# A change to a kernel

A Trainium2 kernel in Tile. Each change is traced through the code before it is run; then its result is given, and at the end why.

## The inputs

From the reference program:

~~~python
D_MODEL = 1024
BATCH = 1
SEQ = 512
DEPTH = 1
MEM_LEN = 256
SSD_HEADS = 16
SSD_HEAD_DIM = 64
SSD_INNER = SSD_HEADS * SSD_HEAD_DIM
SSD_GROUPS = 2
SSD_HEADS_PER_GROUP = SSD_HEADS // SSD_GROUPS
SSD_STATE = 128
SSD_CONV = 4
SSD_CONV_DIM = SSD_INNER + 2 * SSD_GROUPS * SSD_STATE
SSD_CHUNK = 128
RET_HEADS = 8
RET_QK_DIM = 64
RET_V_DIM = 128
RET_QK = RET_HEADS * RET_QK_DIM
RET_INNER = RET_HEADS * RET_V_DIM
RET_CHUNK = 128
ROPE_BASE = 10000.0
MIX_WIDTH = SSD_INNER + RET_INNER
IN_SIZES = (SSD_INNER, SSD_CONV_DIM, SSD_HEADS, RET_QK, RET_QK, RET_INNER, RET_INNER)
IN_COLS = SSD_INNER + SSD_CONV_DIM + SSD_HEADS + 2 * RET_QK + 2 * RET_INNER
XATTN_HEADS = 4
XATTN_HEAD_DIM = D_MODEL // XATTN_HEADS
D_FF = 2752
FFN_CONV = 3
ALPHA = (2.0 * DEPTH) ** 0.25
BETA = (8.0 * DEPTH) ** -0.25
EPS = 1e-5
kernel_name = "hybrid_ssd_retention_deepnorm_layer"
_first_inputs = setup_inputs
_narrow_inputs = setup_inputs
~~~

The reference program's inputs, by name, type and shape:

~~~text
x: float32 [1, 512, 1024]
mem: float32 [1, 256, 1024]
w_in: float32 [1, 1024, 5648]
ssd_conv_w: float32 [1, 4, 1536]
ssd_conv_b: float32 [1, 1536]
ssd_dt_bias: float32 [1, 16]
ssd_a_log: float32 [1, 16]
ssd_d: float32 [1, 16]
ssd_norm_w: float32 [1, 1024]
ret_gn_w: float32 [1, 1024]
ret_gn_b: float32 [1, 1024]
w_mix_out: float32 [1, 2048, 1024]
ln1_g: float32 [1, 1024]
ln1_b: float32 [1, 1024]
w_xq: float32 [1, 1024, 1024]
w_xk: float32 [1, 1024, 1024]
w_xv: float32 [1, 1024, 1024]
w_xo: float32 [1, 1024, 1024]
ln2_g: float32 [1, 1024]
ln2_b: float32 [1, 1024]
w_ffn_up: float32 [1, 1024, 5504]
b_ffn_up: float32 [1, 5504]
ffn_conv_w: float32 [1, 3, 5504]
ffn_conv_b: float32 [1, 5504]
w_ffn_down: float32 [1, 2752, 1024]
ln3_g: float32 [1, 1024]
ln3_b: float32 [1, 1024]
~~~

## The kernel

This version passes the check below. Parts that the changes do not touch are left out, as marked.

~~~python
from contextlib import ExitStack
import concourse.bass as bass
import concourse.tile as tile
from concourse import mybir
from concourse._compat import with_exitstack
F32 = mybir.dt.float32
F32R = mybir.dt.float32r
AF = mybir.ActivationFunctionType
ALU = mybir.AluOpType
AX = mybir.AxisListType
P = 128
T = 512
NT = 4
D = 1024
KD = 8
EPS = 1e-5
ALPHA = 2.0 ** 0.25
NH = 16
RH = 8
# ... lines 20 to 26 stand in the diff
C_KDEC = C_SIN + 128
# ... lines 28 to 34 stand in the diff
def tile_layer(ctx, tc, wst, wdt, xt, xn, memt, rows, small_row, par, cst, mdec, out):
# ... lines 36 to 42 stand in the diff
    mm = ctx.enter_context(tc.tile_pool(name="mm", bufs=4, space=PS))
    ps = ctx.enter_context(tc.tile_pool(name="ps", bufs=4, space=PS))
    uid = [0]
    def nm(s):
        uid[0] += 1
        return f"{s}_{uid[0]}"
    def bank(pool=ps):
        return pool.tile([P, 512], F32, tag="b", name=nm("b"))
    def t2(dt=F32):
        return tmp.tile([P, 512], dt, tag="t2", name=nm("t2"))
# ... lines 53 to 59 stand in the diff
    tt, stt, ts = nc.vector.tensor_tensor, nc.vector.scalar_tensor_tensor, nc.vector.tensor_scalar
    gtt = nc.gpsimd.tensor_tensor
    mmul = nc.tensor.matmul
    def f(t):
        return t.bitcast(F32)
    class Stream:
        def __init__(self):
            self.n = 0
# ... lines 68 to 80 stand in the diff
            while self.n < self.total and self.n <= self.i + LOOK:
                self.push()
            h, l = self.q.pop(0)
            self.i += 1
            return h.rearrange("p (k f) -> p k f", k=n), l.rearrange("p (k f) -> p k f", k=n)
    W = Stream()
    def split_ps(src, h, l):
        nc.scalar.copy(out=h, in_=src)
        tt(out=l, in0=src, in1=f(h), op=sub)
    xT = [slot("x", [P, 4, T], F32R, 4) for _ in range(4)]
# ... lines 91 to 103 stand in the diff
    nc.scalar.dma_start(out=cs, in_=cst)
    ident = cs[:, C_ID:C_ID + P]
# ... lines 106 to 113 stand in the diff
    nc.vector.memset(epst, EPS)
    mhalf = cpool.tile([P, 8], F32, name="mhalf")
    nc.vector.memset(mhalf, -0.5)
    def bcast_row(src):
        r = slot("row", [P, 1024], F32, 2)
        nc.gpsimd.dma_start(out=r, in_=src.partition_broadcast(P))
        return r
    def rsqrt_eps(o, v, n):
        gtt(out=o, in0=v, in1=epst[:, :n], op=add)
        gtt(out=o, in0=o, in1=mhalf[:, :n], op=ALU.pow)
    def mm3(o, a, b, start, stop):
        mmul(o, lhsT=a[0], rhs=b[0], start=start, stop=False)
        mmul(o, lhsT=a[0], rhs=b[1], start=False, stop=False)
        mmul(o, lhsT=a[1], rhs=b[0], start=False, stop=stop)
    def feat_tile(src, n, o=None):
        wh, wl = W.get(8)
        if o is None:
            o = bank(mm)[:, :n]
        for k in range(KD):
            mm3(o, (wh[:, k, :], wl[:, k, :]), src(k), k == 0, k == KD - 1)
        return o
    def tok_half(lhs, nk, nt):
        bs = [bank(mm) for _ in range(nt)]
        for kp in range(0, nk, 2):
            wh, wl = W.get(2)
            for t in range(nt):
                for k in (kp, kp + 1):
                    a = lhs(k, t)
                    if a is None:
                        continue
                    mm3(bs[t], a, (wh[:a[0].shape[0], k - kp, :], wl[:a[0].shape[0], k - kp, :]),
                        k == 0, k == nk - 1 or lhs(k + 1, t) is None)
        return bs
# ... lines 147 to 189 stand in the diff
    nc.scalar.copy(out=wdh, in_=wdv)
    tt(out=wdl, in0=wdv, in1=f(wdh), op=sub)
    b = bank()
    for t in range(NT):
        for k in range(KD):
            mm3(b[:, t * 16:(t + 1) * 16], x_lhs(k, t), (wdh[:, k, :], wdl[:, k, :]), k == 0, k == KD - 1)
    def s64(name):
        return cpool.tile([P, 64], F32, name=name)
    def hb(ap16):
        return ap16.unsqueeze(1).to_broadcast([P, NT, 16])
    def v4(t):
        return t.rearrange("p (c h) -> p c h", c=NT)
    du, de, dn = s64("du"), s64("de"), s64("dn")
    tt(out=v4(du), in0=v4(b[:, :64]), in1=hb(srow[:, 0:16]), op=add)
    ts(out=dn, in0=du, scalar1=-1.0, scalar2=None, op0=mult)
    tt(out=dn, in0=dn, in1=du, op=ALU.min)
    nc.scalar.activation(out=de, in_=dn, func=AF.Exp)
    d1, d2, d3 = s64("d1"), s64("d2"), s64("d3")
    ts(out=d1, in0=de, scalar1=2.0, scalar2=None, op0=add)
    nc.vector.reciprocal(out=d1, in_=d1)
    tt(out=d1, in0=d1, in1=de, op=mult)
    tt(out=d2, in0=d1, in1=d1, op=mult)
    ts(out=d3, in0=d2, scalar1=2.0 / 17, scalar2=2.0 / 15, op0=mult, op1=add)
    for j in (13, 11, 9, 7, 5, 3, 1):
        tt(out=d3, in0=d3, in1=d2, op=mult)
        ts(out=d3, in0=d3, scalar1=2.0 / j, scalar2=None, op0=add)
    tt(out=d3, in0=d3, in1=d1, op=mult)
    dt = s64("dt")
# ... lines 218 to 247 stand in the diff
        for g in range(2):
            mmul(b[:, g * P:(g + 1) * P], lhsT=BT[:, g, tok], rhs=CT[:, g, tok], start=True, stop=True)
        cbm = t2()
        tt(out=cbm[:, :256].rearrange("p (g l) -> p g l", g=2),
           in0=b[:, :256].rearrange("p (g l) -> p g l", g=2),
           in1=triU.unsqueeze(1).to_broadcast([P, 2, P]), op=mult)
# ... lines 254 to 271 stand in the diff
                h = 4 * q + j
                mmul(yb[:, (h % 8) * 64:(h % 8 + 1) * 64], lhsT=es[:, j * P:(j + 1) * P],
                     rhs=xdt[:, h * 64:(h + 1) * 64], start=True, stop=True)
            if q % 2 == 1:
                tt(out=Xc[:, g * 512:(g + 1) * 512], in0=Xc[:, g * 512:(g + 1) * 512], in1=yb, op=add)
        if c > 0:
            for g in range(2):
                b = bank()
                mmul(b, lhsT=CT[:, g, tok], rhs=H[:, g * 512:(g + 1) * 512], start=True, stop=True)
                o = t2()
                tt(out=hv(o, 8), in0=hv(b, 8), in1=col(ev[:, 0, :], c, 8 * g, 8), op=mult)
                gtt(out=Xc[:, g * 512:(g + 1) * 512], in0=Xc[:, g * 512:(g + 1) * 512], in1=o, op=add)
        if c < NT - 1:
            gtt(out=hv(xdt), in0=hv(xdt), in1=col(ev[:, 1, :], c), op=mult)
            for g in range(2):
                b = bank()
                Hg = H[:, g * 512:(g + 1) * 512]
                mmul(b, lhsT=Btm[:, c, g * P:(g + 1) * P], rhs=xdt[:, g * 512:(g + 1) * 512], start=True, stop=True)
                if c == 0:
                    nc.scalar.copy(out=Hg, in_=b)
# ... lines 292 to 339 stand in the diff
            if scale is None:
# ... lines 341 to 432 stand in the diff
        st = stat(12)
        for n in range(2):
            nc.vector.bn_stats(out=st[:, 6 * n:6 * n + 6], in_=a[:, n * 512:(n + 1) * 512])
        mv = stat(2)
        nc.vector.bn_aggr(out=mv, in_=st.rearrange("p (a b) -> p a b", a=2))
        rs = stat(1)
        rsqrt_eps(rs, mv[:, 1:2], 1)
        stt(out=a, in0=a, scalar=mv[:, 0:1], in1=g_, op0=sub, op1=mult)
        stt(out=a, in0=a, scalar=rs, in1=b_, op0=mult, op1=add)
        if dst is None:
            nc.sync.dma_start(out=out[t * P:(t + 1) * P, :], in_=a)
            return
        for g in range(2):
            b = bank()
            for j in range(4):
                nc.tensor.transpose(b[:, j * P:(j + 1) * P], a[:, (4 * g + j) * P:(4 * g + j + 1) * P], ident)
            split_ps(b.rearrange("p (j t) -> p j t", j=4), dst[g][:, :, t * P:(t + 1) * P],
                     dst[2 + g][:, :, t * P:(t + 1) * P])
    lnrow = {}
    lnrow[0] = (bcast_row(rows[1:2, :]), bcast_row(rows[2:3, :]))
    xT = [slot("x", [P, 4, T], F32R, 4) for _ in range(4)]
    for t in range(NT):
# ... lines 455 to 461 stand in the diff
        nc.scalar.copy(out=h, in_=rv)
        tt(out=l, in0=rv, in1=f(h), op=sub)
        memk.append((h, l))
    def mk(k):
        return memk[k // 4][0][:, k % 4, :], memk[k // 4][1][:, k % 4, :]
    def m_lhs(k, t):
        h, l = mk(k)
        return h[:, t * P:(t + 1) * P], l[:, t * P:(t + 1) * P]
    KM = []
    for h in range(XH):
        b = bank(mm)
        for j in range(2):
            feat_tile(mk, 256, b[:, j * 256:(j + 1) * 256])
# ... lines 475 to 482 stand in the diff
    OT = [None] * 8
    def x_head(h):
# ... lines 485 to 491 stand in the diff
        pm = t2(), t2()
        for tp in range(2):
            b = bank()
            for i in range(2):
                t = 2 * tp + i
                for j in range(2):
                    mm3(b[:, i * 256:(i + 1) * 256],
                        (xq[j][:, 0, t * P:(t + 1) * P], xq[j][:, 1, t * P:(t + 1) * P]),
                        (KM[h][:, 0, j, :], KM[h][:, 1, j, :]), j == 0, j == 1)
            mx, nmx, sums = stat(2), stat(2), stat(2)
            nc.vector.reduce_max(out=mx, in_=b.rearrange("p (i m) -> p i m", i=2), axis=AX.X)
            ts(out=nmx, in0=mx, scalar1=-XSCALE, scalar2=None, op0=mult)
            for i in range(2):
                nc.scalar.activation(out=pm[tp][:, i * 256:(i + 1) * 256], in_=b[:, i * 256:(i + 1) * 256],
                                     func=AF.Exp, bias=nmx[:, i:i + 1], scale=XSCALE, accum_out=sums[:, i:i + 1])
            nc.vector.reciprocal(out=sums, in_=sums)
            for i in range(2):
                ts(out=pm[tp][:, i * 256:(i + 1) * 256], in0=pm[tp][:, i * 256:(i + 1) * 256],
                   scalar1=sums[:, i:i + 1], scalar2=None, op0=mult)
        for m in range(2):
            b = bank()
            for t in range(NT):
                o = (t % 2) * 256 + m * P
                nc.tensor.transpose(b[:, t * P:(t + 1) * P], pm[t // 2][:, o:o + P], ident)
            split_ps(b, pT[2 * m], pT[2 * m + 1])
        for j in range(2):
            d0 = h * 256 + j * P
            b = bank()
# ... lines 520 to 524 left out
    lnrow[1] = (bcast_row(rows[3:4, :]), bcast_row(rows[4:5, :]))
    for h in range(XH):
        x_head(h)
    for n in range(2):
        into_acc(tok_half(tok2(lambda k: OT[k]), 6, NT), n, ALPHA)
    for n in range(2):
        into_acc(tok_half(tok2(lambda k: OT[6 + k]), 2, NT), n)
    xT = [slot("x", [P, 4, T], F32R, 4) for _ in range(4)]
    for t in range(NT):
        norm(1, t, xT)
    lnrow[2] = (bcast_row(rows[5:6, :]), bcast_row(rows[6:7, :]))
    ffp = pr[:, P_FF:P_FF + 5 * NFF].rearrange("p (i j) -> p i j", j=5)
    cw = [cpool.tile([P, NFF], F32, name=f"cw{i}") for i in range(3)]
    tt(out=cw[1], in0=ffp[:, :, 0], in1=ffp[:, :, 4], op=mult)
    tt(out=cw[2], in0=ffp[:, :, 1], in1=ffp[:, :, 4], op=mult)
    tt(out=cw[2], in0=cw[2], in1=cw[1], op=add)
    tt(out=cw[0], in0=ffp[:, :, 2], in1=ffp[:, :, 4], op=mult)
    tt(out=cw[0], in0=cw[0], in1=cw[2], op=add)
    tt(out=cw[0], in0=cw[0], in1=ffp[:, :, 3], op=add)
    fix = cpool.tile([P, NFF, 2], F32, name="fix")
    nc.vector.tensor_copy(out=fix[:, :, 0], in_=cw[2])
    nc.vector.tensor_copy(out=fix[:, :, 1], in_=cw[1])
    def ff_conv(i):
        u = feat_tile(xk, T)
        c = t2()
        nc.scalar.activation(out=c, in_=u, func=AF.Identity, bias=cw[0][:, i:i + 1], scale=ffp[:, i, 2:3])
        for d in (1, 2):
# ... lines 552 to 562 stand in the diff
            cu = ff_conv(2 * j + 1)
            n = P
        else:
            ca = ff_conv(42)
            cu = t2()
            nc.scalar.copy(out=cu[:64, :], in_=ca[64:, :])
            nc.scalar.activation(out=ca[:64, :], in_=ca[:64, :], func=AF.Silu)
            n = 64
        tt(out=ca[:n, :], in0=ca[:n, :], in1=cu[:n, :], op=mult)
        nc.scalar.copy(out=hd[:n, 0, :], in_=ca[:n, :])
        tt(out=hd[:n, 1, :], in0=ca[:n, :], in1=f(hd[:n, 0, :]), op=sub)
        return hd
    first = True
    for j0, j1 in ((0, 8), (8, 16), (16, 22)):
# ... lines 577 to 582 left out
        for n in range(2):
            into_acc(tok_half(lhs, j1 - j0, NT), n, ALPHA if first else None)
        first = False
    for t in range(NT):
        norm(2, t, None)
def _feat(w, cols):
    import numpy as np
    w = w[:, cols]
    n = w.shape[1] // P
    return np.ascontiguousarray(w.reshape(KD, P, n, P).transpose(2, 1, 0, 3)).reshape(n, P, 1024)
def _tok(w, rows, cols):
    import numpy as np
    w = w[rows][:, cols]
    k = w.shape[0] // 256
    n = w.shape[1] // 512
    return np.ascontiguousarray(w.reshape(k, 2, P, n, 512).transpose(3, 0, 2, 1, 4)).reshape(n * k, P, 1024)
def _consts():
    import numpy as np
    f32 = np.float32
    i = np.arange(P)
    cst = np.zeros((P, C_W), f32)
    cst[:, C_ID:C_ID + P] = i[:, None] == i[None, :]
    cst[:, C_TRI:C_TRI + P] = i[:, None] <= i[None, :]
    cst[:, C_STR:C_STR + P] = i[:, None] > i[None, :]
    cst[:, C_ONE:C_ONE + P] = 1.0
    freqs = (f32(1.0) / (f32(10000.0) ** np.linspace(0.0, 1.0, 32, dtype=f32))).astype(f32)
    ang = (np.arange(T, dtype=f32)[:, None] * freqs[None, :]).astype(f32).astype(np.float64)
    cst[:, C_COS:C_COS + 128] = np.cos(ang).reshape(NT, P, 32).transpose(1, 0, 2).reshape(P, 128)
    cst[:, C_SIN:C_SIN + 128] = np.sin(ang).reshape(NT, P, 32).transpose(1, 0, 2).reshape(P, 128)
    lg = np.log1p(-np.exp2(-5.0 - np.arange(RH)))
    cst[:, C_KDEC:C_KDEC + 8] = 0.125 * np.exp((127 - i)[:, None] * lg)
    cst[:, C_G:C_G + 8] = np.exp((i + 1)[:, None] * lg)
    cst[:, C_G2:C_G2 + 8] = np.exp(2 * (i + 1)[:, None] * lg)
# ... lines 616 to 621 stand in the diff
    import numpy as np
    f32 = np.float32
    a = {k: np.asarray(v) for k, v in a.items()}
    wi, wo = a["w_in"][0], a["w_mix_out"][0]
# ... lines 626 to 639 stand in the diff
    g.append(_tok(a["w_xo"][0], slice(0, 768), every))
    g.append(_tok(a["w_xo"][0], slice(768, 1024), every))
    ug = []
    fcols = []
    for j in range(21):
        fcols.append(np.arange(P * j, P * j + P))
        fcols.append(np.arange(2752 + P * j, 2752 + P * j + P))
    fcols.append(np.concatenate([np.arange(2688, 2752), np.arange(5440, 5504)]))
    upg = _feat(up, np.concatenate(fcols))
    dnp = np.concatenate([dn, np.zeros((64, 1024), f32)], 0)
    g.append(upg[0:16])
    g.append(_tok(dnp, slice(0, 1024), every))
    g.append(upg[16:32])
    g.append(_tok(dnp, slice(1024, 2048), every))
    g.append(upg[32:])
    g.append(_tok(dnp, slice(2048, 2816), every))
    wst = np.concatenate(g, 0)
    par = np.zeros((P, P_W), f32)
    cw, cb = a["ssd_conv_w"][0], a["ssd_conv_b"][0]
    for i in range(12):
        for j in range(4):
            par[:, P_CONV + 5 * i + j] = cw[j, P * i:P * i + P]
        par[:, P_CONV + 5 * i + 4] = cb[P * i:P * i + P]
    par[:, P_GNW:P_GNW + 8] = a["ret_gn_w"][0].reshape(8, P).T
    par[:, P_GNB:P_GNB + 8] = a["ret_gn_b"][0].reshape(8, P).T
    fw = a["ffn_conv_w"][0]
    for i, cols in enumerate(fcols):
# ... lines 667 to 670 left out
    rows = np.concatenate([a[n] for n in ("ssd_norm_w", "ln1_g", "ln1_b", "ln2_g", "ln2_b", "ln3_g", "ln3_b")], 0)
    srow = np.concatenate([a[n] for n in ("ssd_dt_bias", "ssd_a_log", "ssd_d")], 1)
    x, mem = a["x"][0], a["mem"][0]
    cst, md = _consts()
# ... lines 675 to 686 left out
def kernel(**inputs):
# ... lines 688 to 692 left out
    for name, v in _pack(inputs).items():
        arrays[f"in_{name}"] = v
        args.append(nc.dram_tensor(f"in_{name}", v.shape, mybir.dt.from_np(v.dtype), kind="ExternalInput").ap())
    args.append(nc.dram_tensor("out_y", (T, D), F32, kind="ExternalOutput").ap())
# ... lines 697 to 700 left out
~~~

## The check

Each version is built for the chip and then run in the instruction-level simulator with its race detector on. The run must end, and the outputs must be finite and agree with the reference within bounds. A version can fail by a data race, a semaphore race, a deadlock, NaN or inf, wrong values, a read of memory that it has not written, or a refusal by the build. The simulator fills memory that was never written with NaN and refuses most reads of bytes that still belong to an earlier tile. Tile gives a tile its slot at its first write; tiles of one tag take their slots in the order in which the code first writes them, while other ready work may be reordered; a deadlock over slots is found when the kernel is built.

## Change 1, to the kernel above

~~~diff
--- before.py
+++ after.py
@@ -20,7 +20,9 @@
 XH = 4
 XSCALE = 256 ** -0.5
 NFF = 43
-LOOK = 4
+LOOK = 3
+RAW = 3
+NS = 20
 C_ID, C_TRI, C_STR, C_ONE = 0, 128, 256, 384
 C_COS = 512
 C_SIN = C_COS + 128
@@ -28,7 +30,9 @@
 C_G = C_KDEC + 8
 C_G2 = C_G + 8
 C_RD = C_G2 + 8
-C_W = C_RD + 4
+C_SELC = C_RD + 4
+C_SELH = C_SELC + 4
+C_W = C_SELH + 16
 P_CONV, P_GNW, P_GNB, P_FF = 0, 60, 68, 76
 P_W = P_FF + NFF * 5
 @with_exitstack
@@ -36,7 +40,7 @@
     nc = tc.nc
     PS = bass.MemoryType.PSUM
     cpool = ctx.enter_context(tc.tile_pool(name="cpool", bufs=1))
-    ring = ctx.enter_context(tc.tile_pool(name="ring", bufs=5))
+    ring = ctx.enter_context(tc.tile_pool(name="ring", bufs=4))
     act = ctx.enter_context(tc.tile_pool(name="act", bufs=4))
     tmp = ctx.enter_context(tc.tile_pool(name="tmp", bufs=8))
     sm = ctx.enter_context(tc.tile_pool(name="sm", bufs=4))
@@ -53,7 +57,7 @@
     def slot(tag, shape, dt=F32, bufs=None):
         return act.tile(shape, dt, tag=tag, name=nm(tag), bufs=bufs)
     def big(shape, dt=F32):
-        return slot("s", shape, dt, 9)
+        return slot("s", shape, dt, NS)
     def stat(n):
         return sm.tile([P, n], F32, tag=f"s{n}", name=nm("st"))
     mult, add, sub = ALU.mult, ALU.add, ALU.subtract
@@ -68,13 +72,15 @@
             self.i = 0
             self.q = []
             self.total = wst.shape[0]
-        def push(self):
-            r = ring.tile([P, 1024], F32, tag="raw", name=nm("raw"), bufs=3)
-            nc.sync.dma_start(out=r, in_=wst[self.n])
+        def push(self, parts=1):
+            r = ring.tile([P, 1024], F32, tag="raw", name=nm("raw"), bufs=RAW)
             h = ring.tile([P, 1024], F32R, tag="wh", name=nm("wh"))
             l = ring.tile([P, 1024], F32R, tag="wl", name=nm("wl"))
-            nc.scalar.copy(out=h, in_=r)
-            tt(out=l, in0=r, in1=f(h), op=sub)
+            for i in range(parts):
+                c = slice(i * 1024 // parts, (i + 1) * 1024 // parts)
+                nc.sync.dma_start(out=r[:, c], in_=wst[self.n][:, c])
+                nc.scalar.copy(out=h[:, c], in_=r[:, c])
+                tt(out=l[:, c], in0=r[:, c], in1=f(h[:, c]), op=sub)
             self.q.append((h, l))
             self.n += 1
         def get(self, n):
@@ -91,13 +97,18 @@
     def xk(k):
         return xT[k // 4][:, k % 4, :], xT[2 + k // 4][:, k % 4, :]
     for j in range(4):
-        r = ring.tile([P, 1024], F32, tag="raw", name=nm("raw"), bufs=3)
-        nc.sync.dma_start(out=r, in_=xt[j])
+        r = ring.tile([P, 1024], F32, tag="raw", name=nm("raw"), bufs=RAW)
         rv = r.rearrange("p (k t) -> p k t", k=2)
+        xv = xt[j].rearrange("p (k t) -> p k t", k=2)
         h = xT[j // 2][:, 2 * (j % 2):2 * (j % 2) + 2, :]
         l = xT[2 + j // 2][:, 2 * (j % 2):2 * (j % 2) + 2, :]
-        nc.scalar.copy(out=h, in_=rv)
-        tt(out=l, in0=rv, in1=f(h), op=sub)
+        n = 2 if j == 0 else 1
+        step = 2 // n
+        for i in range(0, 2, step):
+            nc.scalar.dma_start(out=rv[:, i:i + step], in_=xv[:, i:i + step])
+            nc.scalar.copy(out=h[:, i:i + step], in_=rv[:, i:i + step])
+            tt(out=l[:, i:i + step], in0=rv[:, i:i + step], in1=f(h[:, i:i + step]), op=sub)
+        W.push(n)
     cs = cpool.tile([P, C_W], F32, name="cs")
     pr = cpool.tile([P, P_W], F32, name="pr")
     nc.scalar.dma_start(out=pr, in_=par)
@@ -106,8 +117,12 @@
     triU = cs[:, C_TRI:C_TRI + P]
     strict = cs[:, C_STR:C_STR + P]
     ones = cs[:, C_ONE:C_ONE + P]
-    strict_r = cpool.tile([P, P], F32R, name="strict_r")
-    nc.vector.tensor_copy(out=strict_r, in_=strict)
+    sel_c = cs[:, C_SELC:C_SELC + 4]
+    sel_h = cs[:, C_SELH:C_SELH + 16]
+    selc_r = cpool.tile([P, NT, P], F32R, name="selc_r")
+    nc.vector.tensor_copy(out=selc_r, in_=sel_c.unsqueeze(2).to_broadcast([P, NT, P]))
+    selh_r = cpool.tile([P, 16, P], F32R, name="selh_r")
+    nc.vector.tensor_copy(out=selh_r, in_=sel_h.unsqueeze(2).to_broadcast([P, 16, P]))
     srow = cpool.tile([P, 48], F32, name="srow")
     nc.gpsimd.dma_start(out=srow, in_=small_row.partition_broadcast(P))
     epst = cpool.tile([P, 8], F32, name="epst")
@@ -147,43 +162,23 @@
     def x_lhs(k, t):
         h, l = xk(k)
         return h[:, t * P:(t + 1) * P], l[:, t * P:(t + 1) * P]
-    BT = slot("bc", [P, 2, T], F32, 4)
-    CT = slot("bc", [P, 2, T], F32, 4)
-    Btm = slot("bc", [P, NT, 256], F32, 4)
-    X = [big([P, 1024]) for _ in range(NT)]
-    def conv_silu(i, o):
-        u = feat_tile(xk, T)
-        w = [pr[:, P_CONV + 5 * i + j:P_CONV + 5 * i + j + 1] for j in range(5)]
-        c = t2()
-        nc.scalar.activation(out=c, in_=u, func=AF.Identity, bias=w[4], scale=w[3])
-        for d in (1, 2, 3):
-            stt(out=c[:, d:], in0=u[:, :T - d], scalar=w[3 - d], in1=c[:, d:], op0=mult, op1=add)
-        nc.scalar.activation(out=o, in_=c, func=AF.Silu)
-    for g in range(2):
-        conv_silu(8 + g, BT[:, g, :])
-    for g in range(2):
-        conv_silu(10 + g, CT[:, g, :])
-    for g in range(2):
-        b = bank()
-        for c in range(NT):
-            nc.tensor.transpose(b[:, c * P:(c + 1) * P], BT[:, g, c * P:(c + 1) * P], ident)
-        nc.vector.tensor_copy(out=Btm[:, :, g * P:(g + 1) * P], in_=b.rearrange("p (c n) -> p c n", c=NT))
-    for half in range(2):
-        xs = [t2() for _ in range(4)]
-        for j in range(4):
-            conv_silu(4 * half + j, xs[j])
-        for c in range(NT):
-            b = bank()
-            for j in range(4):
-                nc.tensor.transpose(b[:, j * P:(j + 1) * P], xs[j][:, c * P:(c + 1) * P], ident)
-            eng = nc.scalar.copy if c % 2 else nc.vector.tensor_copy
-            eng(out=X[c][:, half * 512:(half + 1) * 512], in_=b)
-    Z = [big([P, 1024]) for _ in range(NT)]
-    for n in range(2):
+    QK = [big([P, 2, 512]) for _ in range(NT)]
+    V = [big([P, 1024]) for _ in range(NT)]
+    for which in range(2):
         for t, b in enumerate(tok_half(x_lhs, KD, NT)):
-            nc.scalar.activation(out=Z[t][:, n * 512:(n + 1) * 512], in_=b, func=AF.Silu)
+            c_ = cs[:, C_COS + 32 * t:C_COS + 32 * t + 32].unsqueeze(1).to_broadcast([P, 16, 32])
+            s_ = cs[:, C_SIN + 32 * t:C_SIN + 32 * t + 32].unsqueeze(1).to_broadcast([P, 16, 32])
+            pc, pn = t2(), t2()
+            bv = b.rearrange("p (h e) -> p h e", e=32)
+            tt(out=pc.rearrange("p (h e) -> p h e", e=32), in0=bv, in1=c_, op=mult)
+            tt(out=pn.rearrange("p (h e) -> p h e", e=32), in0=bv, in1=s_, op=mult)
+            o = QK[t][:, which, :].rearrange("p (h s e) -> p h s e", h=RH, s=2)
+            pcv = pc.rearrange("p (h s e) -> p h s e", h=RH, s=2)
+            pnv = pn.rearrange("p (h s e) -> p h s e", h=RH, s=2)
+            gtt(out=o[:, :, 0, :], in0=pcv[:, :, 0, :], in1=pnv[:, :, 1, :], op=sub)
+            gtt(out=o[:, :, 1, :], in0=pnv[:, :, 0, :], in1=pcv[:, :, 1, :], op=add)
     wd = cpool.tile([P, 128], F32, name="wd")
-    nc.scalar.dma_start(out=wd, in_=wdt)
+    nc.gpsimd.dma_start(out=wd, in_=wdt)
     wdh = cpool.tile([P, KD, 16], F32R, name="wdh")
     wdl = cpool.tile([P, KD, 16], F32R, name="wdl")
     wdv = wd.rearrange("p (k f) -> p k f", k=KD)
@@ -218,30 +213,137 @@
     stt(out=dt, in0=du, scalar=0.0, in1=d3, op0=ALU.max, op1=add)
     ah = cpool.tile([P, 16], F32, name="ah")
     nc.scalar.activation(out=ah, in_=srow[:, 16:32], func=AF.Exp)
-    av = s64("av")
-    stt(out=v4(av), in0=v4(dt), scalar=-1.0, in1=hb(ah), op0=mult, op1=mult)
-    avh = cpool.tile([P, 64], F32R, name="avh")
-    avl = s64("avl")
-    nc.vector.tensor_copy(out=avh, in_=av)
-    tt(out=avl, in0=av, in1=f(avh), op=sub)
+    av = cpool.tile([P, 128], F32, name="av")
+    for j in range(2):
+        stt(out=v4(av[:, 64 * j:64 * j + 64]), in0=v4(dt), scalar=-1.0, in1=hb(ah), op0=mult, op1=mult)
     b = bank()
     for j, m in enumerate((triU, strict, ones)):
-        mmul(b[:, j * 64:(j + 1) * 64], lhsT=m, rhs=av, start=True, stop=True)
+        mmul(b[:, j * 64:(j + 1) * 64], lhsT=m, rhs=av[:, :64], start=True, stop=True)
     ev = cpool.tile([P, 3, 64], F32, name="ev")
     nc.scalar.activation(out=ev, in_=b[:, :192].rearrange("p (j x) -> p j x", j=3), func=AF.Exp)
-    norm_w = bcast_row(rows[0:1, :])
-    maskdec = slot("row", [P, 8, P], F32, 2)
-    nc.gpsimd.dma_start(out=maskdec, in_=mdec)
-    H = slot("bc", [P, 1024], F32, 4)
-    yssd = []
+    b = bank()
+    mmul(b[:, :P], lhsT=av, rhs=triU, start=True, stop=True)
+    cum = cpool.tile([P, P], F32R, name="cum")
+    nc.scalar.copy(out=cum, in_=b[:, :P])
+    tt(out=cum[64:], in0=b[64:, :P], in1=f(cum[64:]), op=sub)
+    ncum = cpool.tile([P, NT, P], F32R, name="ncum")
+    stt(out=ncum, in0=f(cum).unsqueeze(1).to_broadcast([P, NT, P]), scalar=-1.0,
+        in1=sel_c.unsqueeze(2).to_broadcast([P, NT, P]), op0=mult, op1=mult)
+    cumd = [slot("acc", [P, 8, P], F32R, 4) for _ in range(2)]
+    for g in range(2):
+        tt(out=cumd[g], in0=f(cum).unsqueeze(1).to_broadcast([P, 8, P]),
+           in1=sel_h[:, 8 * g:8 * g + 8].unsqueeze(2).to_broadcast([P, 8, P]), op=mult)
+    for n in range(2):
+        for t, b in enumerate(tok_half(x_lhs, KD, NT)):
+            eng = nc.scalar.copy if t % 2 else nc.vector.tensor_copy
+            eng(out=V[t][:, n * 512:(n + 1) * 512], in_=b)
     def hv(t, n=16):
         return t.rearrange("p (h e) -> p h e", h=n)
     def col(v, c, h0=0, n=16, w=64):
         return v[:, c * 16 + h0:c * 16 + h0 + n].unsqueeze(2).to_broadcast([P, n, w])
-    last_ssd = [None]
+    maskdec = slot("row", [P, 8, P], F32, 2)
+    nc.gpsimd.dma_start(out=maskdec, in_=mdec)
+    R = cpool.tile([P, 4, P], F32, name="R")
+    YT = [big([P, 2, T]) for _ in range(4)]
+    def ret_chunk(c):
+        q_, k_ = QK[c][:, 0, :], QK[c][:, 1, :]
+        QT, KT = t2(), t2()
+        for src, dst in ((q_, QT), (k_, KT)):
+            b = bank()
+            for j in range(4):
+                nc.tensor.transpose(b[:, j * P:(j + 1) * P], src[:, j * P:(j + 1) * P], ident)
+            (nc.scalar.copy if src is q_ else nc.vector.tensor_copy)(out=dst, in_=b)
+        st8 = stat(48)
+        mv = stat(16)
+        yb = [None, None]
+        for g in range(2):
+            sT = t2()
+            b = bank()
+            for j in range(4):
+                r0 = 64 * g
+                sl = slice(j * P, (j + 1) * P)
+                mmul(b[:, j * P:(j + 1) * P], lhsT=KT[r0:r0 + 64, sl], rhs=QT[r0:r0 + 64, sl], start=True, stop=True)
+            tt(out=hv(sT, 4), in0=hv(b, 4), in1=maskdec[:, 4 * g:4 * g + 4, :], op=mult)
+            yb[g] = bank()
+            for j in range(4):
+                h = 2 * j + g
+                r0 = 64 * g
+                sl = slice(j * P, (j + 1) * P)
+                o = yb[g][:, j * P:(j + 1) * P]
+                mmul(o, lhsT=sT[:, j * P:(j + 1) * P], rhs=V[c][:, h * P:(h + 1) * P], start=True, stop=c == 0)
+                if c > 0:
+                    mmul(o, lhsT=QT[r0:r0 + 64, sl], rhs=R[r0:r0 + 64, h // 2, :], start=False, stop=True)
+                nc.vector.bn_stats(out=st8[:, 6 * h:6 * h + 6], in_=o)
+                nc.vector.bn_aggr(out=mv[:, 2 * h:2 * h + 2], in_=st8[:, 6 * h:6 * h + 6])
+        if c < NT - 1:
+            kd = t2()
+            gtt(out=hv(kd, 8), in0=hv(k_, 8), in1=cs[:, C_KDEC:C_KDEC + 8].unsqueeze(2).to_broadcast([P, 8, 64]), op=mult)
+            b = bank()
+            for h in range(RH):
+                r0 = 64 * (h % 2)
+                mmul(b[r0:r0 + 64, (h // 2) * P:(h // 2 + 1) * P], lhsT=kd[:, h * 64:(h + 1) * 64],
+                     rhs=V[c][:, h * P:(h + 1) * P], start=True, stop=True)
+            bv = b.rearrange("p (j e) -> p j e", j=4)
+            if c == 0:
+                nc.scalar.copy(out=R, in_=bv)
+            else:
+                tt(out=R, in0=R, in1=cs[:, C_RD:C_RD + 4].unsqueeze(2).to_broadcast([P, 4, P]), op=mult)
+                tt(out=R, in0=R, in1=bv, op=add)
+        mvv = mv.rearrange("p (h s) -> p h s", s=2)
+        rs, nb = stat(8), stat(8)
+        gtt(out=rs, in0=mvv[:, :, 1], in1=cs[:, C_G2:C_G2 + 8], op=mult)
+        rsqrt_eps(rs, rs, 8)
+        gtt(out=rs, in0=rs, in1=cs[:, C_G:C_G + 8], op=mult)
+        for g in range(2):
+            yn = t2()
+            for j in range(4):
+                h = 2 * j + g
+                ts(out=yn[:, j * P:(j + 1) * P], in0=yb[g][:, j * P:(j + 1) * P], scalar1=mvv[:, h, 0:1],
+                   scalar2=rs[:, h:h + 1], op0=sub, op1=mult)
+            b = bank()
+            for j in range(4):
+                nc.tensor.transpose(b[:, j * P:(j + 1) * P], yn[:, j * P:(j + 1) * P], ident)
+            for j in range(2):
+                nc.scalar.copy(out=YT[2 * g + j][:, :, c * P:(c + 1) * P],
+                               in_=b[:, 256 * j:256 * j + 256].rearrange("p (j t) -> p j t", j=2))
+    for c in range(NT):
+        ret_chunk(c)
+    BT = big([P, 2, T])
+    CT = big([P, 2, T])
+    Btm = big([P, NT, 256])
+    X = [big([P, 1024]) for _ in range(NT)]
+    def conv_silu(i, o):
+        u = feat_tile(xk, T)
+        w = [pr[:, P_CONV + 5 * i + j:P_CONV + 5 * i + j + 1] for j in range(5)]
+        c = t2()
+        nc.scalar.activation(out=c, in_=u, func=AF.Identity, bias=w[4], scale=w[3])
+        for d in (1, 2, 3):
+            stt(out=c[:, d:], in0=u[:, :T - d], scalar=w[3 - d], in1=c[:, d:], op0=mult, op1=add)
+        nc.scalar.activation(out=o, in_=c, func=AF.Silu)
+    for g in range(2):
+        conv_silu(8 + g, BT[:, g, :])
+    for g in range(2):
+        conv_silu(10 + g, CT[:, g, :])
+    for g in range(2):
+        b = bank()
+        for c in range(NT):
+            nc.tensor.transpose(b[:, c * P:(c + 1) * P], BT[:, g, c * P:(c + 1) * P], ident)
+        nc.vector.tensor_copy(out=Btm[:, :, g * P:(g + 1) * P], in_=b.rearrange("p (c n) -> p c n", c=NT))
+    for half in range(2):
+        xs = [t2() for _ in range(4)]
+        for j in range(4):
+            conv_silu(4 * half + j, xs[j])
+        for c in range(NT):
+            b = bank()
+            for j in range(4):
+                nc.tensor.transpose(b[:, j * P:(j + 1) * P], xs[j][:, c * P:(c + 1) * P], ident)
+            eng = nc.scalar.copy if c % 2 else nc.vector.tensor_copy
+            eng(out=X[c][:, half * 512:(half + 1) * 512], in_=b)
+    norm_w = bcast_row(rows[0:1, :])
+    H = big([P, 1024])
     def ssd_chunk(c):
         tok = slice(c * P, (c + 1) * P)
-        Xc, Zc = X[c], Z[c]
+        Xc = X[c]
         xdt = slot("acc", [P, 1024], F32, 4)
         tt(out=hv(xdt), in0=hv(Xc), in1=col(dt, c), op=mult)
         b = bank()
@@ -254,18 +356,14 @@
         gtt(out=hv(Xc), in0=hv(Xc), in1=srow[:, 32:48].unsqueeze(2).to_broadcast([P, 16, 64]), op=mult)
         yb = None
         for q in range(4):
-            rh, rl = t2(F32R), t2(F32R)
-            trib = triU.unsqueeze(1).to_broadcast([P, 4, P])
-            gtt(out=hv(rh, 4), in0=trib, in1=col(f(avh), c, 4 * q, 4, P), op=mult)
-            gtt(out=hv(rl, 4), in0=trib, in1=col(avl, c, 4 * q, 4, P), op=mult)
+            g = q // 2
             sg = bank()
-            mmul(sg, lhsT=strict_r, rhs=rh, start=True, stop=False)
-            mmul(sg, lhsT=strict_r, rhs=rl, start=False, stop=True)
+            mmul(sg, lhsT=selc_r[:, c, :], rhs=cumd[g][:, 4 * (q % 2):4 * (q % 2) + 4, :], start=True, stop=False)
+            mmul(sg, lhsT=ncum[:, c, :], rhs=selh_r[:, 4 * q:4 * q + 4, :], start=False, stop=True)
             es = t2()
             nc.scalar.activation(out=es, in_=sg, func=AF.Exp)
-            g = q // 2
-            tt(out=hv(es, 4), in0=hv(es, 4),
-               in1=cbm[:, g * P:(g + 1) * P].unsqueeze(1).to_broadcast([P, 4, P]), op=mult)
+            stt(out=hv(es, 4), in0=hv(es, 4), scalar=1.0,
+                in1=cbm[:, g * P:(g + 1) * P].unsqueeze(1).to_broadcast([P, 4, P]), op0=ALU.min, op1=mult)
             if q % 2 == 0:
                 yb = bank()
             for j in range(4):
@@ -292,48 +390,50 @@
                 else:
                     gtt(out=hv(Hg, 8), in0=hv(Hg, 8), in1=col(ev[:, 2, :], c, 8 * g, 8), op=mult)
                     tt(out=Hg, in0=Hg, in1=b, op=add)
-        tt(out=Xc, in0=Xc, in1=Zc, op=mult)
-        ss = stat(2)
-        for g in range(2):
-            nc.scalar.activation(out=Zc[:, g * 512:(g + 1) * 512], in_=Xc[:, g * 512:(g + 1) * 512],
-                                 func=AF.Square, accum_out=ss[:, g:g + 1])
-        rs = stat(2)
-        ts(out=rs, in0=ss, scalar1=1.0 / 512, scalar2=None, op0=mult)
-        rsqrt_eps(rs, rs, 2)
-        for g in range(2):
-            stt(out=Xc[:, g * 512:(g + 1) * 512], in0=Xc[:, g * 512:(g + 1) * 512], scalar=rs[:, g:g + 1],
-                in1=norm_w[:, g * 512:(g + 1) * 512], op0=mult, op1=mult)
-        yh, yl = big([P, 8, P], F32R), big([P, 8, P], F32R)
-        for g in range(2):
-            b = bank()
-            for j in range(4):
-                nc.tensor.transpose(b[:, j * P:(j + 1) * P], Xc[:, (4 * g + j) * P:(4 * g + j + 1) * P], ident)
-            split_ps(b.rearrange("p (j t) -> p j t", j=4), yh[:, 4 * g:4 * g + 4, :], yl[:, 4 * g:4 * g + 4, :])
-        yssd.append((yh, yl))
     for c in range(NT):
         ssd_chunk(c)
-    QK = [slot("qk", [P, 2, 512], F32, 4) for _ in range(NT)]
-    for which in range(2):
-        for t, b in enumerate(tok_half(x_lhs, KD, NT)):
-            c_ = cs[:, C_COS + 32 * t:C_COS + 32 * t + 32].unsqueeze(1).to_broadcast([P, 16, 32])
-            s_ = cs[:, C_SIN + 32 * t:C_SIN + 32 * t + 32].unsqueeze(1).to_broadcast([P, 16, 32])
-            pc, pn = t2(), t2()
-            bv = b.rearrange("p (h e) -> p h e", e=32)
-            tt(out=pc.rearrange("p (h e) -> p h e", e=32), in0=bv, in1=c_, op=mult)
-            tt(out=pn.rearrange("p (h e) -> p h e", e=32), in0=bv, in1=s_, op=mult)
-            o = QK[t][:, which, :].rearrange("p (h s e) -> p h s e", h=RH, s=2)
-            pcv = pc.rearrange("p (h s e) -> p h s e", h=RH, s=2)
-            pnv = pn.rearrange("p (h s e) -> p h s e", h=RH, s=2)
-            gtt(out=o[:, :, 0, :], in0=pcv[:, :, 0, :], in1=pnv[:, :, 1, :], op=sub)
-            gtt(out=o[:, :, 1, :], in0=pnv[:, :, 0, :], in1=pcv[:, :, 1, :], op=add)
-    V = [slot("bc", [P, 1024], F32, 4) for _ in range(NT)]
-    for n in range(2):
-        for t, b in enumerate(tok_half(x_lhs, KD, NT)):
-            eng = nc.scalar.copy if t % 2 else nc.vector.tensor_copy
-            eng(out=V[t][:, n * 512:(n + 1) * 512], in_=b)
     acc = [slot("acc", [P, 1024], F32, 4) for _ in range(NT)]
     for t in range(NT):
         tc.keep_in_program_order(nc.gpsimd.dma_start(out=acc[t], in_=xn[t * P:(t + 1) * P, :]))
+    def twice_silu(b):
+        o = t2()
+        nc.scalar.activation(out=o, in_=b, func=AF.Tanh, scale=0.5)
+        stt(out=o, in0=o, scalar=1.0, in1=b, op0=add, op1=mult)
+        return o
+    yret = [None] * 8
+    for j in range(8):
+        sg = twice_silu(feat_tile(xk, T))
+        y = YT[2 * (j % 2) + j // 4][:, (j // 2) % 2, :]
+        ts(out=y, in0=y, scalar1=pr[:, P_GNW + j:P_GNW + j + 1], scalar2=pr[:, P_GNB + j:P_GNB + j + 1],
+           op0=mult, op1=add)
+        stt(out=sg, in0=sg, scalar=0.5, in1=y, op0=mult, op1=mult)
+        yr = big([P, 2, T], F32R)
+        nc.scalar.copy(out=yr[:, 0, :], in_=sg)
+        tt(out=yr[:, 1, :], in0=sg, in1=f(yr[:, 0, :]), op=sub)
+        yret[j] = yr
+    yssd = []
+    for n in range(2):
+        zs = tok_half(x_lhs, KD, NT)
+        for t, b in enumerate(zs):
+            sz = twice_silu(b)
+            Xh = X[t][:, n * 512:(n + 1) * 512]
+            gtt(out=Xh, in0=Xh, in1=sz, op=mult)
+            ss = stat(1)
+            junk = t2()
+            nc.scalar.activation(out=junk, in_=Xh, func=AF.Square, accum_out=ss)
+            rs = stat(1)
+            ts(out=rs, in0=ss, scalar1=1.0 / 2048, scalar2=None, op0=mult)
+            rsqrt_eps(rs, rs, 1)
+            ts(out=rs, in0=rs, scalar1=0.5, scalar2=None, op0=mult)
+            stt(out=Xh, in0=Xh, scalar=rs, in1=norm_w[:, n * 512:(n + 1) * 512], op0=mult, op1=mult)
+    for t in range(NT):
+        ys = slot("x", [P, 2, 8, P], F32R, 4)
+        for g in range(2):
+            b = bank()
+            for j in range(4):
+                nc.tensor.transpose(b[:, j * P:(j + 1) * P], X[t][:, (4 * g + j) * P:(4 * g + j + 1) * P], ident)
+            split_ps(b.rearrange("p (j t) -> p j t", j=4), ys[:, 0, 4 * g:4 * g + 4, :], ys[:, 1, 4 * g:4 * g + 4, :])
+        yssd.append(ys)
     def into_acc(bs, n, scale=None):
         for t, b in enumerate(bs):
             a = acc[t][:, n * 512:(n + 1) * 512]
@@ -341,92 +441,14 @@
                 tt(out=a, in0=a, in1=b, op=add)
             else:
                 stt(out=a, in0=a, scalar=scale, in1=b, op0=mult, op1=add)
-    for n in range(2):
-        into_acc(tok_half(lambda k, t: (yssd[t][0][:, k, :], yssd[t][1][:, k, :]), KD, NT), n, ALPHA)
-    R = cpool.tile([P, 4, P], F32, name="R")
-    YT = [big([P, 2, T]) for _ in range(4)]
-    def ret_chunk(c):
-        q_, k_ = QK[c][:, 0, :], QK[c][:, 1, :]
-        QT, KT = t2(), t2()
-        for src, dst in ((q_, QT), (k_, KT)):
-            b = bank()
-            for j in range(4):
-                nc.tensor.transpose(b[:, j * P:(j + 1) * P], src[:, j * P:(j + 1) * P], ident)
-            (nc.scalar.copy if src is q_ else nc.vector.tensor_copy)(out=dst, in_=b)
-        st8 = stat(48)
-        mv = stat(16)
-        yb = [None, None]
-        for g in range(2):
-            sT = t2()
-            b = bank()
-            for j in range(4):
-                r0 = 64 * g
-                sl = slice(j * P, (j + 1) * P)
-                mmul(b[:, j * P:(j + 1) * P], lhsT=KT[r0:r0 + 64, sl], rhs=QT[r0:r0 + 64, sl], start=True, stop=True)
-            tt(out=hv(sT, 4), in0=hv(b, 4), in1=maskdec[:, 4 * g:4 * g + 4, :], op=mult)
-            yb[g] = bank()
-            for j in range(4):
-                h = 2 * j + g
-                r0 = 64 * g
-                sl = slice(j * P, (j + 1) * P)
-                o = yb[g][:, j * P:(j + 1) * P]
-                mmul(o, lhsT=sT[:, j * P:(j + 1) * P], rhs=V[c][:, h * P:(h + 1) * P], start=True, stop=c == 0)
-                if c > 0:
-                    mmul(o, lhsT=QT[r0:r0 + 64, sl], rhs=R[r0:r0 + 64, h // 2, :], start=False, stop=True)
-                nc.vector.bn_stats(out=st8[:, 6 * h:6 * h + 6], in_=o)
-                nc.vector.bn_aggr(out=mv[:, 2 * h:2 * h + 2], in_=st8[:, 6 * h:6 * h + 6])
-        if c < NT - 1:
-            kd = t2()
-            gtt(out=hv(kd, 8), in0=hv(k_, 8), in1=cs[:, C_KDEC:C_KDEC + 8].unsqueeze(2).to_broadcast([P, 8, 64]), op=mult)
-            b = bank()
-            for h in range(RH):
-                r0 = 64 * (h % 2)
-                mmul(b[r0:r0 + 64, (h // 2) * P:(h // 2 + 1) * P], lhsT=kd[:, h * 64:(h + 1) * 64],
-                     rhs=V[c][:, h * P:(h + 1) * P], start=True, stop=True)
-            bv = b.rearrange("p (j e) -> p j e", j=4)
-            if c == 0:
-                nc.scalar.copy(out=R, in_=bv)
-            else:
-                tt(out=R, in0=R, in1=cs[:, C_RD:C_RD + 4].unsqueeze(2).to_broadcast([P, 4, P]), op=mult)
-                tt(out=R, in0=R, in1=bv, op=add)
-        mvv = mv.rearrange("p (h s) -> p h s", s=2)
-        rs, nb = stat(8), stat(8)
-        gtt(out=rs, in0=mvv[:, :, 1], in1=cs[:, C_G2:C_G2 + 8], op=mult)
-        rsqrt_eps(rs, rs, 8)
-        gtt(out=rs, in0=rs, in1=cs[:, C_G:C_G + 8], op=mult)
-        for g in range(2):
-            yn = t2()
-            for j in range(4):
-                h = 2 * j + g
-                ts(out=yn[:, j * P:(j + 1) * P], in0=yb[g][:, j * P:(j + 1) * P], scalar1=mvv[:, h, 0:1],
-                   scalar2=rs[:, h:h + 1], op0=sub, op1=mult)
-            b = bank()
-            for j in range(4):
-                nc.tensor.transpose(b[:, j * P:(j + 1) * P], yn[:, j * P:(j + 1) * P], ident)
-            for j in range(2):
-                nc.scalar.copy(out=YT[2 * g + j][:, :, c * P:(c + 1) * P],
-                               in_=b[:, 256 * j:256 * j + 256].rearrange("p (j t) -> p j t", j=2))
-    for c in range(NT):
-        ret_chunk(c)
-    yret = [None] * 8
-    for j in range(8):
-        b = feat_tile(xk, T)
-        sg = t2()
-        nc.scalar.activation(out=sg, in_=b, func=AF.Silu)
-        y = YT[2 * (j % 2) + j // 4][:, (j // 2) % 2, :]
-        ts(out=y, in0=y, scalar1=pr[:, P_GNW + j:P_GNW + j + 1], scalar2=pr[:, P_GNB + j:P_GNB + j + 1],
-           op0=mult, op1=add)
-        tt(out=sg, in0=sg, in1=y, op=mult)
-        yr = slot("qk", [P, 2, T], F32R, 4) if j % 2 == 0 else big([P, 2, T], F32R)
-        nc.scalar.copy(out=yr[:, 0, :], in_=sg)
-        tt(out=yr[:, 1, :], in0=sg, in1=f(yr[:, 0, :]), op=sub)
-        yret[j] = yr
     def tok2(src):
         def lhs(k, t):
             return src(k)[:, 0, t * P:(t + 1) * P], src(k)[:, 1, t * P:(t + 1) * P]
         return lhs
     for n in range(2):
-        into_acc(tok_half(tok2(lambda k: yret[k]), KD, NT), n)
+        into_acc(tok_half(tok2(lambda k: yret[k]), KD, NT), n, ALPHA)
+    for n in range(2):
+        into_acc(tok_half(lambda k, t: (yssd[t][:, 0, k, :], yssd[t][:, 1, k, :]), KD, NT), n)
     def norm(i, t, dst):
         g_, b_ = lnrow[i]
         a = acc[t]
@@ -455,7 +477,7 @@
         norm(0, t, xT)
     memk = []
     for j in range(2):
-        r = ring.tile([P, 1024], F32, tag="raw", name=nm("raw"), bufs=3)
+        r = ring.tile([P, 1024], F32, tag="raw", name=nm("raw"), bufs=RAW)
         nc.sync.dma_start(out=r, in_=memt[j])
         h, l = big([P, 4, 256], F32R), big([P, 4, 256], F32R)
         rv = r.rearrange("p (k m) -> p k m", k=4)
@@ -475,8 +497,7 @@
         km = big([P, 2, 512], F32R)
         split_ps(b, km[:, 0, :], km[:, 1, :])
         KM.append(km.rearrange("p a (j m) -> p a j m", j=2))
-    VM = [slot("bc", [P, 2, 1024], F32R, 4)[:, :, :] if False else
-          (slot("bc", [P, 1024], F32R, 4), slot("bc", [P, 1024], F32R, 4)) for _ in range(2)]
+    VM = [(big([P, 1024], F32R), big([P, 1024], F32R)) for _ in range(2)]
     for n in range(2):
         for t, b in enumerate(tok_half(m_lhs, KD, 2)):
             split_ps(b, VM[t][0][:, n * 512:(n + 1) * 512], VM[t][1][:, n * 512:(n + 1) * 512])
@@ -485,7 +506,7 @@
         xq = []
         for j in range(2):
             b = feat_tile(xk, T)
-            q = slot("qk", [P, 2, T], F32R, 4)
+            q = big([P, 2, T], F32R)
             split_ps(b, q[:, 0, :], q[:, 1, :])
             xq.append(q)
         pT = [t2(F32R) for _ in range(4)]
@@ -552,11 +573,8 @@
             stt(out=c[:, d:], in0=u[:, :T - d], scalar=ffp[:, i, 2 - d:3 - d], in1=c[:, d:], op0=mult, op1=add)
         tt(out=c[:, 0:2], in0=c[:, 0:2], in1=fix[:, i, :], op=sub)
         return c
-    tags = ["s"] * 9 + ["qk"] * 4 + ["bc"] * 4
-    nb = {"s": 9, "qk": 4, "bc": 4}
-    order = [tags[(7 * i) % 17] for i in range(17)]
     def hidden(j):
-        hd = slot(order[j % 17], [P, 2, T], F32R, nb[order[j % 17]])
+        hd = big([P, 2, T], F32R)
         if j < 21:
             ca = ff_conv(2 * j)
             nc.scalar.activation(out=ca, in_=ca, func=AF.Silu)
@@ -616,6 +634,9 @@
     for j in range(4):
         cst[:64, C_RD + j] = np.exp(128 * lg[2 * j])
         cst[64:, C_RD + j] = np.exp(128 * lg[2 * j + 1])
+    part = i % 64
+    cst[:, C_SELC:C_SELC + 4] = (part // 16)[:, None] == np.arange(4)[None, :]
+    cst[:, C_SELH:C_SELH + 16] = (part % 16)[:, None] == np.arange(16)[None, :]
     md = 0.125 * np.exp(-(i + 1)[:, None, None] * lg[None, [0, 2, 4, 6, 1, 3, 5, 7], None]) * (i[:, None, None] <= i[None, None, :])
     return cst, md.astype(f32)
 def _pack(a):
@@ -626,14 +647,14 @@
     up, dn = a["w_ffn_up"][0], a["w_ffn_down"][0]
     every = slice(None)
     g = []
+    g.append(_tok(wi, every, slice(2576, 3600)))
+    g.append(_tok(wi, every, slice(3600, 4624)))
     g.append(_feat(wi, slice(2048, 2560)))
     g.append(_feat(wi, slice(1024, 2048)))
+    g.append(_feat(wi, slice(4624, 5648)))
     g.append(_tok(wi, every, slice(0, 1024)))
-    g.append(_tok(wi, every, slice(2576, 3600)))
-    g.append(_tok(wi, every, slice(3600, 4624)))
+    g.append(_tok(wo, slice(1024, 2048), every))
     g.append(_tok(wo, slice(0, 1024), every))
-    g.append(_feat(wi, slice(4624, 5648)))
-    g.append(_tok(wo, slice(1024, 2048), every))
     g.append(_feat(a["w_xk"][0], every))
     g.append(_tok(a["w_xv"][0], every, every))
     g.append(_feat(a["w_xq"][0], every))
~~~

### Trace

**Step 1. The diff, in order.**
- Constants: `LOOK` 4 to 3, `RAW = 3`, `NS = 20`; `cs` gains columns 796 to 815.
- Pools: ring `bufs` 5 to 4; `big` (tag "s") 9 to `NS`.
- `push(parts)`: DMA, copy and subtract in column pieces.
- Input loop: x loads move to the scalar queue, with one `W.push(n)` per trip.
- `strict_r` goes; `selc_r` [P,4,128] and `selh_r` [P,16,128] come.
- QK and V move to the front, into tag "s"; `wd` loads from gpsimd.
- `av` widens to 128; `cum`, `ncum` and two `cumd` (tag "acc") replace `avh`, `avl`.
- Retention moves before the convolution; BT, CT, Btm and H go to "s".
- `ssd_chunk`: new decay matmuls, and a `min` with 1.0 before the mask; the Z gating leaves.
- The gates use Tanh; Z is projected late, and `ys` takes tag "x".
- Output projections swap; VM, q and hidden tiles go to "s"; tags "qk" and "bc" vanish.
- `_pack` reorders the weight groups.

**Step 2. Does the weight order still match?** Consumption is QK (2576:3600), V (3600:4624), B and C (2048:2560), x channels (1024:2048), the retention gate (4624:5648), z (0:1024), `yret` against rows 1024:2048, then `yssd` against rows 0:1024. The eight `g.append` lines give that order.

**Step 3. Can the ring lock?** Four pushes happen before the first `get`, filling the four `wh` and four `wl` slots. At `get` 0 the test `self.n <= self.i + LOOK` is 4 <= 3, so nothing is pushed. At `get` 1 it is 4 <= 4, and group 4 takes the slot of group 0, whose matmuls are already written. A middle `get` i pushes group i+3 into the slot of group i-1; at the end `self.n < self.total` stops it. The three raw slots alternate x and weight tiles, each read right after its load. With parts=2 the slices are 0:512 and 512:1024, covering the tile. No later reader blocks an earlier writer.

**Step 4. Do the other tags rotate?** First writes in "s" are QK 4, V 4, YT 4, BT, CT, Btm, X 4 and H: 4+4+4+3+4+1 = 20, all twenty slots. The next are `yr` 0 to 7, which can take QK and V slots, since `ret_chunk(3)` is already written. In "acc", `cumd` takes two and `xdt` of chunks 0 and 1 the other two; chunk 2 reuses chunk 0's. The four `acc` tiles come after the last chunk. Four `ys` in "x" follow the last use of the old `xT`, the z projection. The "row" tag holds `maskdec` and `norm_w`, both finished before `lnrow[0]`. No cycle shows in these tags.

**Step 5. Is the new decay right?** `mmul(b[:, :P], lhsT=av, rhs=triU)` puts the prefix sum of column m on partition m, and the two 64-column halves of `av` duplicate it. `cum` keeps the rounded value on partitions 0 to 63, and `tt(out=cum[64:], ...)` puts the remainder on 64 to 127. `part = i % 64` selects both halves. The first matmul into `sg` gives cum at l; the second subtracts cum at s. That equals the former strict segment sum for l >= s. Operands are all F32R, and 512 columns fill one bank.

**Step 6. Can the masked half overflow?** For l < s the difference is positive, so `nc.scalar.activation(out=es, in_=sg, func=AF.Exp)` may reach infinity, where the old strict mask gave exp(0). The `scalar=1.0 ... op0=ALU.min` turns infinity into 1 before `cbm` zeroes it, so no NaN follows. Whether `es` itself overflows depends on `ssd_a_log` and the step sizes, which are not printed. This remains a possible failure on the way.

**Step 7. Are the gates scaled right?** `twice_silu` returns 2·silu. The retention branch multiplies by 0.5. The SSD branch divides the squares by 2048 = 4·512 and scales `rs` by 0.5, which restores the norm. `ALPHA` moves to the first accumulation, the `yret` one.

**Step 8. Does SBUF hold it?** Bytes per partition.
- Tag "s": 20 × 4096 = 81920. "x": 4 × 8192 = 32768. "acc": 16384. "row": 8192. Sum 139264.
- Ring: raw 12288, `wh` 16384, `wl` 16384. Sum 45056.
- `tmp`: 8 × 2048 = 16384.
- `cpool`: `cs` 3264, `pr` 1164, the three `wd` tiles 1536, `selc_r` 2048, `selh_r` 8192, `srow` 192, `epst` and `mhalf` 64, seven 64-wide tiles 1792, `ah` 64, `av` 512, `ev` 768, `cum` 512, `ncum` 2048, `R` 2048, `cw` and `fix` 860. Sum 25064.
- `sm`: about 1664 after padding.

The total is 227432 bytes, about 222.1 KiB. The Trainium skill's SBUF page gives 224 KiB active, of which about 208 KiB (212992 bytes) is usable after the 16 KiB descriptor scratch. The excess is about 14 KiB.

**Step 9. Does the same count fit the passing code?** Old "s" 36864, "bc" 16384, "qk" 16384, "x" 32768, "acc" 16384 and "row" 8192 make 126976; ring 53248; `tmp` 16384; `cpool` about 12952; `sm` 1664. The sum is 211224 bytes, 206.3 KiB, under about 208 KiB by about 1.5 KiB. The change adds 12288 net in the act pool and about 12112 in `cpool`, and returns only 8192 from the ring, a growth of about 16 KiB. The counts agree with a 208 KiB limit. The lines that create the builder object are left out, so a smaller scratch area cannot be excluded, but no printed line makes one.

**Step 10. Weighing.** The arithmetic, slot order and weight order hold. The space total is the same on every schedule and is met at build time, before the overflow of step 6 could matter. The forecast is that the build refuses the kernel for lack of SBUF; the doubt is the unseen scratch setting, since 222.1 KiB would fit a nearly full 224.

Verdict before the run: the build refuses it (chance of passing: 33 in 100).

### Result

The version was refused by the build.

~~~text
ValueError: Not enough space for pool "tmp" with 16 kb per partition, max_allocated=0 in MemoryType.SB. There was 3.28125 kb per partition left
  Pool allocated at kernel.py:45
  line 719, in kernel: tile_layer(tc, *args)
~~~

## Trying a fix

Step 8 found this excess. The message sets `tmp`'s 16 KiB against 3.28125 KiB left; with `sm`'s 1664 bytes after it, 14688 bytes are missing. `NS = 20` is the loosest count: at most sixteen "s" tiles must coexist, so four slots can return 16384 bytes.

~~~diff
--- before.py
+++ after.py
@@ -23,5 +23,5 @@
 LOOK = 3
 RAW = 3
-NS = 20
+NS = 16
 C_ID, C_TRI, C_STR, C_ONE = 0, 128, 256, 384
 C_COS = 512
~~~

After `tmp`, 3360 bytes remain for `sm`, which needs about 1664. Retention holds 12 "s" tiles, SSD 12 and the gates at most 4 YT + 4 X + 8 `yr` = 16. Cross-attention likely peaks at 13 and the feed-forward at about 8. Later first writes wait only on earlier uses, so no slot cycle shows. The main doubts are left-out allocations and faults the build had hidden, such as the unmasked exponential of step 6. Chance of passing: 83 in 100.

The patched version produced NaN or inf.

~~~text
NonfiniteError: dt.float32@b_284_1794_set:[[512, 128], [1, 512]]_acted has 1684 nonfinite elements, 2.569580078125%
~~~

### A second try, on top of the first

The space fault is gone; the fault it hid is step 6's. Counting `nm` calls gives `H` 280, then `xdt` 281, `b` 282, `cbm` 283 and `sg` 284, so `b_284` is chunk 0's first decay bank, q = 0. Its activation has 1684 nonfinite values among 65536. For l < s the new `sg` is cum at l minus cum at s, which is positive, and `Exp` passes the float32 range. The old `strict_r` product gave 0 there. The change's `ALU.min` with 1.0 stands after `Exp`, too late for a check on the activation itself. The exponent needs an upper bound of 0 before `Exp`; where l >= s it is already at most 0, apart from rounding. `ev` sums nonpositive terms and cross-attention subtracts its maximum, so neither needs this.

~~~diff
--- before.py
+++ after.py
@@ -362,5 +362,6 @@
             mmul(sg, lhsT=ncum[:, c, :], rhs=selh_r[:, 4 * q:4 * q + 4, :], start=False, stop=True)
             es = t2()
-            nc.scalar.activation(out=es, in_=sg, func=AF.Exp)
+            ts(out=es, in0=sg, scalar1=0.0, scalar2=None, op0=ALU.min)
+            nc.scalar.activation(out=es, in_=es, func=AF.Exp)
             stt(out=hv(es, 4), in0=hv(es, 4), scalar=1.0,
                 in1=cbm[:, g * P:(g + 1) * P].unsqueeze(1).to_broadcast([P, 4, P]), op0=ALU.min, op1=mult)
~~~

Every exponent is now at most 0, so `Exp` stays within 0 and 1 and the mask zeroes the l < s half as before. The added `ts` reads one PSUM bank and writes the existing `es`, so slots and space stay the same, and the later `min` with 1.0 changes nothing. Retention and convolution stand before `b_284`. The late gates, the `yret` order and the precision of `cum` have not yet been shown by a run. Chance of passing: 87 in 100.

The patched version passed the check.

The pass confirms both repairs together: `NS = 16` leaves room for the pools, and the bound before `Exp` keeps `es` finite. It was not run on a chip. The space fault is cured. The second patch only meets the simulator's finiteness check: by the printed code the later `min` already turned the infinity into 1 and the mask turned that into 0, so the masked values do not change. Given up are four spare "s" slots; one vector instruction per `sg` is added. The `scalar=1.0 ... op0=ALU.min` is now redundant and could go. The cross-attention count, a guess at left-out lines, is not tested alone.

## Why change 1 failed

Pools open together share one partition, so their slots must fit in it whatever the schedule; this is the message's rule, and the Trainium skill's SBUF page, about 208 KiB usable, agrees. The kernel before the change fitted: it had neither `selc_r` nor `selh_r`, and its tags "s", "qk" and "bc" together held 17 slots of 4096 bytes, against 20 in "s" after it.

The second rule is the simulator's: an activation's own result must be finite, even where a later instruction would bound or mask it. Before the change, the product of `strict_r` with the `triU`-masked operands summed an empty segment for l < s, so the exponent was 0 there. A difference of two prefix sums loses that zero, and for the activation's result to be finite whatever the inputs, a bound or a mask on the exponent has to stand before `Exp`.

The trace in hindsight. Step 8 decided the first build. Its sums, recounted, stand: `cpool` 25064, act 139264, ring 45056, total 227432. They leave 3608 bytes of 212992 before `tmp`; the message says 3360. Of the 248 between them, 88 is 32-byte padding of `pr`, `cw` and `fix`; the rest likely lies in left-out lines or the reserve. The message settles step 9's doubt: no smaller scratch area made room. Step 6 foresaw the second fault, and the first try's run met it once a program was built. Its remark that the `min` turns infinity into 1 did not help, since the run stopped at the activation's result.

To carry over. When a change adds materialised constants or raises a pool's slot count, add up bytes per partition over all pools against about 208 KiB. When it replaces a masked sum by a difference of prefix sums that can be large and positive where the mask will drop it, bound the exponent before `Exp` if the activation's own result must be finite; a bound after it cannot provide that.
